# A change to a kernel

A Trainium2 kernel in raw Bass for eight cores. Each change is traced through the code before it is run; then its result is given, and at the end why.

## The inputs

From the reference program:

~~~python
D_MODEL = 1024
BATCH = 1
SEQ = 256
DEPTH = 1
MIX_WIDTH = D_MODEL
FOURIER_WIDTH = D_MODEL // 4
FOURIER_GROUPS = 4
FOURIER_GROUP_DIM = FOURIER_WIDTH // FOURIER_GROUPS
ATTN_WIDTH = MIX_WIDTH - FOURIER_WIDTH
HEAD_DIM = 64
ATTN_HEADS = ATTN_WIDTH // HEAD_DIM
IN_PROJ_WIDTH = FOURIER_WIDTH + 3 * ATTN_WIDTH
DILATED_BRANCHES = ((128, 1), (512, 4), (2048, 16))
Q_BLOCK = 128
ROPE_THETA = 10000.0
NEG_INF = -1e30
PEER_N_KEYS = 128
PEER_N_EXPERTS = PEER_N_KEYS * PEER_N_KEYS
PEER_HEADS = 8
PEER_KEY_DIM = 128
PEER_HALF = PEER_KEY_DIM // 2
PEER_TOPK = 16
TOKEN_CHUNK = 128
LN_EPS = 1e-5
DEEPNORM_ALPHA = (2.0 * DEPTH) ** 0.25
DEEPNORM_BETA = (8.0 * DEPTH) ** -0.25
kernel_name = "hymba_fnet_longnet_peer_encoder"
_drawn_inputs = setup_inputs
def setup_inputs(seed: int = 0) -> dict:
    key = jax.random.key(seed)
    ks = jax.random.split(key, 18)
    d = D_MODEL
    x = _normal(ks[0], (BATCH, SEQ, d), 1.0)
    c = _normal(ks[1], (BATCH, d), 1.0)
    positions = (jnp.arange(SEQ, dtype=jnp.int32)[None, :]
                 + jax.random.randint(ks[2], (BATCH, 1), 0, 1024, dtype=jnp.int32))
    w_ada = _normal(ks[3], (DEPTH, d, 6 * d), 0.2 * d ** -0.5)
    b_ada = _normal(ks[4], (DEPTH, 6 * d), 0.01)
    w_in = _normal(ks[5], (DEPTH, d, IN_PROJ_WIDTH), d ** -0.5)
    b_in = _normal(ks[6], (DEPTH, IN_PROJ_WIDTH), 0.01)
    w_fourier = _normal(ks[7], (DEPTH, FOURIER_GROUPS, FOURIER_GROUP_DIM, FOURIER_GROUP_DIM), FOURIER_GROUP_DIM ** -0.5)
    w_out = _normal(ks[8], (DEPTH, MIX_WIDTH, d), DEEPNORM_BETA * MIX_WIDTH ** -0.5)
    b_out = _normal(ks[9], (DEPTH, d), 0.01)
    ln1_gain = 1.0 + _normal(ks[10], (DEPTH, d), 0.02)
    ln1_bias = _normal(ks[11], (DEPTH, d), 0.02)
    w_peer_q = _normal(ks[12], (DEPTH, d, PEER_HEADS * PEER_KEY_DIM), d ** -0.5)
    peer_subkeys = _normal(ks[13], (DEPTH, PEER_HEADS, 2, PEER_N_KEYS, PEER_HALF), PEER_HALF ** -0.5)
    peer_u = _normal(ks[14], (DEPTH, PEER_N_EXPERTS, d), d ** -0.5)
    peer_v = _normal(ks[15], (DEPTH, PEER_N_EXPERTS, d), DEEPNORM_BETA)
    ln2_gain = 1.0 + _normal(ks[16], (DEPTH, d), 0.02)
    ln2_bias = _normal(ks[17], (DEPTH, d), 0.02)
    return {"x": x, "c": c, "positions": positions,
            "w_ada": w_ada, "b_ada": b_ada, "w_in": w_in, "b_in": b_in,
            "w_fourier": w_fourier, "w_out": w_out, "b_out": b_out,
            "ln1_gain": ln1_gain, "ln1_bias": ln1_bias,
            "w_peer_q": w_peer_q, "peer_subkeys": peer_subkeys,
            "peer_u": peer_u, "peer_v": peer_v,
            "ln2_gain": ln2_gain, "ln2_bias": ln2_bias}
def setup_inputs(seed=0):
    import zlib
    import numpy as np
    out = dict(_drawn_inputs(seed))
    spreads = {}
    factors = {'b_in': 3.024, 'ln2_gain': 2.86, 'ln2_bias': 2.874}
    for name, (base, spread) in spreads.items():
        noise = np.random.default_rng([zlib.crc32(name.encode()), seed]).standard_normal(out[name].shape)
        drawn = base * np.exp(spread * noise) if base else spread * noise
        out[name] = __import__('jax').numpy.asarray(drawn.astype(out[name].dtype))
    for name, factor in factors.items():
        out[name] = (out[name] * factor).astype(out[name].dtype)
    return out
~~~

## The kernel

This version passes the check below. Parts that the changes do not touch are left out, as marked.

~~~python
import math
import numpy as np
import concourse.bass as bass
from concourse import mybir
from contextlib import ExitStack
NCORES = 8
D, S = 1024, 256
KD = D // 128
OWN = S // NCORES
NJ = 128 // OWN
QC = D // NJ
FW, AW, NH, HD = 256, 768, 12, 64
NI = NH // NJ
NEXP, NK, PH, TOPK = 16384, 128, 8, 16
ALPHA = 2.0 ** 0.25
EPS = 1e-5
HEAD = [[2 * j, (8, 10, 9, 11)[j], 2 * j + 1] for j in range(NJ)]
WK, WV, WQ, WF, WEND = 0, AW, 2 * AW, 3 * AW, 3 * AW + FW
T_IDENT, T_MASK, T_SEQ, T_SUM, T_SAME, T_FREQ, T_IOTA, T_GROUP, T_END = (
    0, 128, 384, 512, 576, 704, 736, 752, 756)
R_GAIN1, R_BIAS1, R_GAIN2, R_BIAS2, R_END = (n * QC for n in range(5))
R_GATE1, R_BOUT, R_GATE2, R_SPREAD = (n * QC for n in range(4))
R_OPEN_END = R_SPREAD + 128
M_C, M_SCALE1, M_SHIFT1, M_SCALE2, M_SHIFT2, M_VALUE, M_END = 0, 8, 16, 24, 32, 40, 46
SLOTS = 18
GATHERS = 2 * TOPK
HALF = TOPK // 2
LOW_DVE = 512
def peer_encoder(nc, x, xq, pos, small, rows, open_rows, in_bias, table, chan, ada1, win, wmid, w_fourier, skt,
                 peer_u, peer_v, out):
    f32, f32r, i32, u32 = mybir.dt.float32, mybir.dt.float32r, mybir.dt.int32, mybir.dt.uint32
    ALU, ACT, AX = mybir.AluOpType, mybir.ActivationFunctionType, mybir.AxisListType
    with ExitStack() as ctx:
        base = (nc.sbuf_base + 63) // 64 * 64
        top = [0]
        def at(name, word, n, dt=f32):
            return nc.alloc_sbuf_tensor_at(name, [128, n], dt, offset=base + 4 * word)
        def new(name, n, dt=f32):
            top[0] += (n + 7) // 8 * 8
            return at(name, top[0] - (n + 7) // 8 * 8, n, dt)
        def sem(name):
            return ctx.enter_context(nc.semaphore(name))
        SLOT = [9216 * (n // 2) + 4096 * (n % 2) for n in range(8)]
        top[0] = 36864
        piece = [at(f"slot{n}", SLOT[n], 4096 + 1024 * (n % 2)) for n in range(8)]
        experts = at("experts", SLOT[4], SLOTS * D)
        STAGE = SLOT[7]
        rows4 = at("rows4", STAGE, R_END + NI * HD)
        bias_row = at("bias_row", STAGE + 1216, AW + FW)
        wfd = at("wfd", STAGE + 2240, 256)
        chans = at("chans", STAGE + 2496, 256)
        win_hi = [at(f"win_hi{q}", SLOT[2 * q], 2 * 2 * AW, f32r) for q in range(4)]
        win_lo = [at(f"win_lo{q}", SLOT[2 * q + 1], 2 * WEND, f32r) for q in range(4)]
        R1, R2, R3 = top[0], top[0] + 2048, top[0] + 4096
        top[0] += 6144
        hn = at("hn", R1, 2048)
        keys = at("keys", R1, 2 * AW)
        skT = at("skT", R1, PH * NK)
        hnT = at("hnT", R2, KD * S)
        keyT = at("keyT", R2, 6 * S)
        hT_hi = at("hT_hi", R3, KD * S, f32r)
        hT_lo = at("hT_lo", R2, KD * S, f32r)
        vals = at("vals", R3, 2 * AW)
        h2x = at("h2x", R3, KD * 128)
        prob, probT = new("prob", NI * S), new("probT", NI * S)
        wsel = at("wsel", top[0] - 2 * NI * S, GATHERS * OWN)
        mod2 = at("mod2", top[0] - 2 * NI * S, 2 * QC)
        acc, rope_w = at("acc", top[0] - 2 * NI * S, 512), at("rope_w", top[0] - 2 * NI * S + 512, 192)
        rowq, row_open = new("rowq", R_END), new("row_open", R_OPEN_END)
        xqs, x1, gate1, gate2, tq, hq = (new(n, QC) for n in ("xqs", "x1", "gate1", "gate2", "tq", "hq"))
        ht = at("ht", top[0] - 5 * QC, 2 * 2 * S)
        qr = at("qr", top[0] - 5 * QC, 2 * NI * HD)
        gtn, gt = new("gtn", KD * 64), new("gt", KD * 64)
        subs = at("subs", top[0] - 1024, 512)
        cands = at("cands", top[0] - 512, 512)
        mixT, h2T, qpT = new("mixT", KD * OWN), new("h2T", KD * OWN), new("qpT", 2 * 128)
        wcs = new("wcs", 512)
        qz = new("qz", NH * OWN)
        const = new("const", T_END)
        smalls = new("smalls", M_END)
        ones = new("ones", 128)
        csil, csilr = new("csil", 8), new("csilr", KD * OWN)
        modc, modc2 = new("modc", 16), new("modc2", 16)
        poss, posf = new("poss", 3, i32), new("posf", 3)
        rope_t = new("rope_t", 96)
        rope_cs = new("rope_cs", 192)
        stat, stat4 = new("stat", 16), new("stat4", 6 * NJ)
        eps = new("eps", 2)
        smax, ssum = new("smax", 6), new("ssum", 6)
        zt = new("zt", 128)
        subx = at("subx", R2, 512)
        candx = at("candx", R2 + 512, 256)
        onehot = at("onehot", R2 + 768, 256)
        cand8 = at("cand8", R2 + 1024, 64)
        sv, tv = new("sv", 64), new("tv", 32)
        si, tpos = new("si", 64, u32), new("tpos", 32, u32)
        sif, places = new("sif", 64), new("places", 16, u32)
        key_id, ids = new("key_id", 16), new("ids", 32, i32)
        gate, gsum, dots, act_w = new("gate", 32), new("gsum", 4), new("dots", 32), new("act_w", 32)
        assert base + 4 * top[0] <= 229376, top[0]
        PS = ctx.enter_context(nc.psum_tensor("PS", [128, 4096], f32))
        SCORE, PROBT = (7, 2, 5), (4, 1, 3)
        FLIP = (2, 5, 6, 7)
        SUB = ((0, 6), (1, 7))
        def bank(n, a=0, b=512):
            return PS[:, 512 * n + a:512 * n + b]
        group4 = const[:, T_GROUP:T_GROUP + NJ]
        stat_own, stat_quads = (a.rearrange("p (j b) -> p j b", j=NJ) for a in (stat4[:, :], bank(5, 0, 6 * NJ)))
        ident = const[:, T_IDENT:T_IDENT + 128]
        mask = const[:, T_MASK:T_MASK + S]
        seq = const[:, T_SEQ:T_SEQ + 128].rearrange("p (t n) -> p t n", t=2)
        seq_sum = const[:, T_SUM:T_SUM + 64]
        same_token = const[:, T_SAME:T_SAME + 128]
        sel4 = row_open[0:4, R_SPREAD:R_OPEN_END]
        own = const[:, T_SAME:T_SAME + OWN]
        freq = const[:, T_FREQ:T_FREQ + 32]
        iota16 = const[:, T_IOTA:T_IOTA + 16]
        hn3 = hn[:, :].rearrange("p (t d) -> p t d", t=2)
        hnT3 = hnT[:, :].rearrange("p (k t) -> p k t", k=KD)
        ht4 = ht[:, :].rearrange("p (b k t) -> p b k t", b=2, k=2)
# ... lines 121 to 127 left out
        keys3 = keys[:, :].rearrange("p (t n) -> p t n", t=2)
        keyT3 = keyT[:, :].rearrange("p (n t) -> p n t", n=6)
        vals3 = vals[:, :].rearrange("p (t n) -> p t n", t=2)
        prob3 = prob[:, :].rearrange("p (i k) -> p i k", i=NI)
        probT4 = probT[:, :].rearrange("p (i k q) -> p i k q", i=NI, k=2)
        mixT3 = mixT[:, :].rearrange("p (k t) -> p k t", k=KD)
        h2T4 = h2T[:, :].rearrange("p (b j t) -> p b j t", b=2, j=NJ)
        qz3 = qz[:, :].rearrange("p (i n) -> p i n", i=NI)
        wcs4 = wcs[:, :].rearrange("p (n c m) -> p n c m", n=2, c=2)
        wfd3 = wfd[:, :].rearrange("p (n m) -> p n m", n=2)
        skT3 = skT[:, :].rearrange("p (h k) -> p h k", h=PH)
        rope_cs4 = rope_cs[:, :].rearrange("p (a t f) -> p a t f", a=2, t=3)
        rope_w4 = rope_w[:, :].rearrange("p (a t f) -> p a t f", a=2, t=3)
        subs4 = subs[:, :].rearrange("p (s b k) -> p s b k", s=2, b=2)
        wsel3 = wsel[:, :].rearrange("p (n t) -> p n t", n=GATHERS)
        def row(n):
            return rowq[:, n:n + QC]
        def expert(n):
            return experts[:, n % SLOTS * D:(n % SLOTS + 1) * D]
        def expert_in(eng, n):
            eng.wait_ge(in_expert[n % SLOTS], 16 * (n // SLOTS + 1))
        ADA, WIN = [0, 2, 4, 6], [1, 3, 5, 7]
        OUT, GATE1, SCALE2, SHIFT2, GATE2, PEERQ = 8, 10, 12, 14, 16, 18
        ada3 = [piece[n][:, :].rearrange("p (k n) -> p k n", k=KD) for n in ADA]
        win3 = [piece[n][:, :].rearrange("p (k n) -> p k n", k=2) for n in WIN]
        def mid3(n):
            return piece[n % 8][:, 0:4096].rearrange("p (k n) -> p k n", k=4)
        in_small, in_x, in_table, in_rows, in_open, in_stage = (
            sem("in_small"), [sem("in_x0"), sem("in_x1")], sem("in_table"), sem("in_rows"),
            sem("in_open"), sem("in_stage"))
        in_wf, in_xq, in_sk, in_bias_row = sem("in_wf"), sem("in_xq"), sem("in_sk"), sem("in_bias_row")
        in_piece = [sem(f"in_piece{n}") for n in range(20)]
        in_half = [sem(f"in_half{n}") for n in range(5)]
        in_expert = [sem(f"in_expert{n}") for n in range(SLOTS)]
        stored = sem("stored")
        wf_zero, ones_ok, qz_zero, csil_ok, csilr_ok = (
            sem("wf_zero"), sem("ones_ok"), sem("qz_zero"), sem("csil_ok"), sem("csilr_ok"))
        pe_rows, rows_ok, hn_ok, pe_hnT, hnT_ok = (
            sem("pe_rows"), sem("rows_ok"), sem("hn_ok"), sem("pe_hnT"), sem("hnT_ok"))
        pe_gt, gtn_ok, pe_wcs, wcs_ok = sem("pe_gt"), sem("gtn_ok"), sem("pe_wcs"), sem("wcs_ok")
        whi_ok, wlo_dve, wlo_pool, hth_ok, htl_ok = (
            sem("whi_ok"), sem("wlo_dve"), sem("wlo_pool"), sem("hth_ok"), sem("htl_ok"))
        var_ok, root_ok, ang_ok, sin_ok = sem("var_ok"), sem("root_ok"), sem("ang_ok"), sem("sin_ok")
        acc_ok, pe_mod, mod_ok, hT_dve, hT_act, gt_ok = (
            sem("acc_ok"), sem("pe_mod"), sem("mod_ok"), sem("hT_dve"), sem("hT_act"), sem("gt_ok"))
        pe_q, pe_k, pe_v, pe_win = sem("pe_q"), sem("pe_k"), sem("pe_v"), sem("pe_win")
        rope_q, rope_k, pe_qT, qz_ok, pe_kT, kT_dve, kT_act, v_ok, zt_ok = (
            sem("rope_q"), sem("rope_k"), sem("pe_qT"), sem("qz_ok"), sem("pe_kT"), sem("kT_dve"),
            sem("kT_act"), sem("v_ok"), sem("zt_ok"))
        pe_score, smax_ok, exp_ok, norm_ok, pe_pT, pT_ok = (
            sem("pe_score"), sem("smax_ok"), sem("exp_ok"), sem("norm_ok"), sem("pe_pT"), sem("pT_ok"))
        pe_av, pe_mixa, mixa_ok, mix_ok, pe_z = (
            sem("pe_av"), sem("pe_mixa"), sem("mixa_ok"), sem("mix_ok"), sem("pe_z"))
        pe_gate, pe_mod2, mod2_ok, pe_mod2T, modc2_ok = (
            sem("pe_gate"), sem("pe_mod2"), sem("mod2_ok"), sem("pe_mod2T"), sem("modc2_ok"))
        h2x_ok = sem("h2x_ok")
        ms_ok, pe_stats, hq_ok, pe_hqT, h2T_ok = (
            sem("ms_ok"), sem("pe_stats"), sem("hq_ok"), sem("pe_hqT"), sem("h2T_ok"))
        pe_q2, q2_ok, pe_qpT, qpT_ok, pe_sub, sub_ok, pe_hrep = (
            sem("pe_q2"), sem("q2_ok"), sem("pe_qpT"), sem("qpT_ok"), sem("pe_sub"), sem("sub_ok"), sem("pe_hrep"))
        ids_ok, topv_ok, gexp_ok, dot_ok, gelu_ok, wsel_ok, pe_y = (
            sem("ids_ok"), sem("topv_ok"), sem("gexp_ok"), sem("dot_ok"), sem("gelu_ok"), sem("wsel_ok"), sem("pe_y"))
        final_ok = sem("final_ok")
        dve_chain, topk_chain, pool_chain = sem("dve_chain"), sem("topk_chain"), sem("pool_chain")
        block = ctx.enter_context(nc.Block())
        @block.sync
        def _(sp):
            for t in range(2):
                sp.dma_start(hn3[:, t, :], x[t]).then_inc(in_x[t], 16)
            sp.dma_start(smalls[:, :], small).then_inc(in_small, 16)
            sp.dma_start(poss[:, :], pos).then_inc(in_small, 16)
            sp.dma_start(const[:, :], table).then_inc(in_table, 16)
            for n in (*range(16), PEERQ, PEERQ + 1, GATE2, GATE2 + 1):
                slot = piece[n % 8]
                if n == 7:
                    sp.wait_ge(pe_wcs, 1)
                if n in (8, 10, 12, 14):
                    sp.wait_ge(pe_win, (n - 8) // 2 + 1)
                if n == PEERQ:
                    sp.wait_ge(pe_gate, 1)
                if n == GATE2:
                    sp.wait_ge(pe_z, 1)
                if n in ADA:
                    sp.dma_start(slot[:, :], ada1[n // 2]).then_inc(in_piece[n], 16)
                elif n in WIN:
                    sp.dma_start(slot[:, 0:WEND], win[n // 2, :, 0:WEND]).then_inc(in_half[n // 2], 16)
                    sp.dma_start(slot[:, WEND:], win[n // 2, :, WEND:]).then_inc(in_piece[n], 16)
                elif n == PEERQ + 1:
                    sp.dma_start(slot[:, 0:2048], wmid[n - 8, :, 0:2048]).then_inc(in_half[4], 16)
                    sp.dma_start(slot[:, 2048:4096], wmid[n - 8, :, 2048:4096]).then_inc(in_piece[n], 16)
                else:
                    sp.dma_start(slot[:, 0:4096], wmid[n - 8]).then_inc(in_piece[n], 16)
                if n == PEERQ + 1:
                    sp.wait_ge(pe_kT, 4)
                    sp.dma_start(skT[:, :], skt).then_inc(in_sk, 16)
            sp.wait_ge(final_ok, 1)
            sp.dma_start(out, hq[:, :]).then_inc(stored, 16)
            sp.wait_ge(stored, 16)
        @block.gpsimd
        def _(pool):
            pool.memset(wfd[:, :], 0.0).then_inc(wf_zero, 1)
            pool.memset(qz[:, :], 0.0).then_inc(qz_zero, 1)
            pool.wait_ge(wf_zero, 1)
            for g in range(4):
                h0 = (g % 2) * 64
                pool.dma_start(wfd3[h0:h0 + 64, g // 2, h0:h0 + 64], w_fourier[g]).then_inc(in_wf, 16)
            count = [0]
            def link(ins):
                count[0] += 1
                ins.then_inc(pool_chain, 1)
                pool.wait_ge(pool_chain, count[0])
            pool.wait_ge(in_small, 32)
            pool.wait_ge(in_table, 16)
            link(pool.tensor_copy(posf[:, :], poss[:, :]))
            for t in range(3):
                for a in range(2):
                    last = pool.tensor_scalar(rope_w4[:, a, t, :], freq, posf[:, t:t + 1], None, ALU.mult)
            link(last)
            TURN = 2.0 * math.pi
            C1 = 6.28125
            C2 = float(np.float32(np.round((TURN - C1) * 2 ** 21) / 2 ** 21))
            C3 = float(np.float32(TURN - C1 - C2))
            ROUND = 12582912.0
            for a, lead in ((0, 0.25), (1, 0.0)):
                w, n = rope_w[:, 96 * a:96 * a + 96], rope_cs[:, 96 * a:96 * a + 96]
                link(pool.tensor_scalar(n, w, 1.0 / TURN, lead, ALU.mult, ALU.add))
                link(pool.tensor_scalar(n, n, ROUND, None, ALU.add))
                link(pool.tensor_scalar(n, n, ROUND, None, ALU.subtract))
                for part in (C1, C2, C3):
                    link(pool.tensor_scalar(rope_t[:, :], n, -part, None, ALU.mult))
                    link(pool.tensor_tensor(w, w, rope_t[:, :], ALU.add))
                if a == 0:
                    link(pool.tensor_scalar(w, w, math.pi / 2, None, ALU.add))
                lim = 3.1415925
                link(pool.tensor_scalar(w, w, -lim, lim, ALU.max, ALU.min))
            pool.tensor_copy(posf[:, :], poss[:, :]).then_inc(ang_ok, 1)
            for q in range(4):
                for kk in range(2):
                    pool.wait_ge(whi_ok, 2 * q + kk + 1)
                    c = slice(LOW_DVE, 2 * AW)
                    pool.tensor_tensor(lo3[q][:, kk, c], win3[q][:, kk, c], hi3[q][:, kk, c].bitcast(f32),
                                       ALU.subtract).then_inc(wlo_pool, 1)
            for n in range(2 * GATHERS):
                if n < GATHERS and n % HALF == 0:
                    pool.wait_ge(ids_ok, n // HALF + 1)
                before = n - SLOTS
                if before >= 0:
                    pool.wait_ge(*((dot_ok, before + 1) if before < GATHERS else (pe_y, before - GATHERS + 1)))
                r = n % GATHERS
                pool.indirect_dma_start(expert(n), None, peer_u if n < GATHERS else peer_v,
                                        bass.IndirectOffsetOnAxis(ap=ids[:, r:r + 1], axis=0))\
                    .then_inc(in_expert[n % SLOTS], 16)
        @block.scalar
        def _(act):
            act.dma_start(bias_row[0:1, :], in_bias).then_inc(in_bias_row, 16)
            act.dma_start(rows4[0:4, :], rows).then_inc(in_rows, 16)
            act.dma_start(row_open[0:4, :], open_rows).then_inc(in_open, 16)
            act.dma_start(chans[:, :], chan).then_inc(in_stage, 16)
            act.dma_start(xqs[:, :], xq).then_inc(in_xq, 16)
            act.wait_ge(in_small, 32)
            act.activation(csil[:, :], smalls[:, M_C:M_C + 8], ACT.Silu).then_inc(csil_ok, 1)
            roots = [0]
            def root():
                roots[0] += 1
                act.wait_ge(var_ok, roots[0])
                act.activation(stat[:, 14:15], stat[:, 13:14], ACT.Sqrt, bias=eps[:, 0:1]).then_inc(root_ok, 1)
            root()
            root()
            act.wait_ge(pe_rows, 1)
# ... lines 297 to 303 left out
            def upper_weights(q, kk):
                act.wait_ge(acc_ok, q + 1)
                act.wait_ge(*((in_half[q], 16) if kk == 0 else (in_piece[WIN[q]], 16)))
                act.activation(hi3[q][:, kk, :], win3[q][:, kk, 0:2 * AW], ACT.Copy).then_inc(whi_ok, 1)
# ... lines 308 to 326 left out
            act.wait_ge(pe_qT, 1)
            act.wait_ge(qz_zero, 1)
            act.activation(qz3[0:64, 0, :], bank(7, 0, 128)[0:64, :], ACT.Copy)
            act.activation(qz3[64:128, 1, 64:128], bank(7, 64, 128)[64:128, :], ACT.Copy)
# ... lines 331 to 361 left out
            act.wait_ge(pe_q2, 1)
            act.activation(tq[:, :], bank(2, 0, QC), ACT.Copy).then_inc(q2_ok, 1)
            act.wait_ge(pe_qpT, 1)
            act.activation(qpT[:, :], bank(4, 0, 256), ACT.Copy).then_inc(qpT_ok, 1)
# ... lines 366 to 380 left out
        def _(dve):
            count = {}
            def link(ins, signal=None):
                s = dve_chain if signal is None else signal
                count[id(s)] = count.get(id(s), 0) + 1
                ins.then_inc(s, 1)
                dve.wait_ge(s, count[id(s)])
            roots, means = [0], [0]
            def inverse_root():
                roots[0] += 1
                dve.wait_ge(root_ok, roots[0])
                link(dve.reciprocal(stat[:, 15:16], stat[:, 14:15]))
            def normalise_tile(t):
                for n in range(2):
                    link(dve.bn_stats(stat[:, 6 * n:6 * n + 6], hn3[:, t, 512 * n:512 * n + 512]))
                link(dve.bn_aggr(stat[:, 12:14], stat[:, 0:12].rearrange("p (a b) -> p a b", a=2)), var_ok)
                inverse_root()
                link(dve.tensor_scalar(hn3[:, t, :], hn3[:, t, :], stat[:, 12:13], stat[:, 15:16],
                                       ALU.subtract, ALU.mult), hn_ok)
            def quad_statistics(src):
                link(dve.bn_stats(stat[:, 0:6], src))
                link(dve.tensor_tensor(stat_own, stat[:, 0:6].unsqueeze(1).to_broadcast([128, NJ, 6]),
                                       group4.unsqueeze(2).to_broadcast([128, NJ, 6]), ALU.mult), ms_ok)
                means[0] += 1
                dve.wait_ge(pe_stats, means[0])
                link(dve.bn_aggr(stat[:, 12:14], stat_quads), var_ok)
            def weigh(q):
                dve.wait_ge(in_piece[ADA[q]], 16)
                if q >= 1:
                    dve.wait_ge(pe_mod, q)
                w = ada3[q]
                link(dve.tensor_scalar(acc[:, :], w[:, 0, :], csil[:, 0:1], None, ALU.mult))
                for k in range(1, KD):
                    link(dve.scalar_tensor_tensor(acc[:, :], w[:, k, :], csil[:, k:k + 1], acc[:, :],
                                                  ALU.mult, ALU.add), acc_ok if k == KD - 1 else None)
            def lower_weights(q, kk):
                dve.wait_ge(whi_ok, 2 * q + kk + 1)
                c = slice(0, LOW_DVE)
                dve.tensor_tensor(lo3[q][:, kk, c], win3[q][:, kk, c], hi3[q][:, kk, c].bitcast(f32),
                                  ALU.subtract).then_inc(wlo_dve, 1)
            def rotate(src, dst, tmp, n, t):
                s3, d3 = (a.rearrange("p (n two f) -> p n two f", two=2, f=32) for a in (src, dst))
                t3 = tmp.rearrange("p (n two f) -> p n two f", two=2, f=32)
                cs, sn = (rope_cs4[:, a, t, :].unsqueeze(1).to_broadcast([128, n, 32]) for a in range(2))
                dve.tensor_tensor(t3[:, :, 0, :], s3[:, :, 1, :], sn, ALU.mult)
                dve.tensor_tensor(t3[:, :, 1, :], s3[:, :, 0, :], sn, ALU.mult)
                dve.tensor_tensor(d3[:, :, 0, :], s3[:, :, 0, :], cs, ALU.mult)
                link(dve.tensor_tensor(d3[:, :, 1, :], s3[:, :, 1, :], cs, ALU.mult))
                link(dve.tensor_tensor(d3[:, :, 0, :], d3[:, :, 0, :], t3[:, :, 0, :], ALU.subtract))
                return dve.tensor_tensor(d3[:, :, 1, :], d3[:, :, 1, :], t3[:, :, 1, :], ALU.add)
            dve.memset(eps[:, :], EPS)
            link(dve.memset(ones[:, :], 1.0), ones_ok)
            for t in range(2):
                dve.wait_ge(in_x[t], 16)
                normalise_tile(t)
            dve.wait_ge(csil_ok, 1)
            dve.tensor_copy(csilr3, csil[:, :].unsqueeze(2).to_broadcast([128, KD, OWN])).then_inc(csilr_ok, 1)
            for q in range(4):
                weigh(q)
                dve.wait_ge(pe_mod, q + 1)
                k = 2 * q
                dve.scalar_tensor_tensor(modc[:, k:k + 2], bank(7, 4 * q, 4 * q + 2), 1.0,
                                         smalls[:, M_SCALE1 + k:M_SCALE1 + k + 2], ALU.add, ALU.add)
                link(dve.tensor_tensor(modc[:, 8 + k:10 + k], bank(7, 4 * q + 2, 4 * q + 4),
                                       smalls[:, M_SHIFT1 + k:M_SHIFT1 + k + 2], ALU.add), mod_ok)
                dve.wait_ge(hnT_ok, 4)
                if q >= 2:
# ... lines 448 to 478 left out
                dve.wait_ge(exp_ok, i + 1)
                link(dve.reciprocal(ssum[:, 3 + i:4 + i], ssum[:, i:i + 1]))
                dve.tensor_scalar(prob3[:, i, :], prob3[:, i, :], ssum[:, 3 + i:4 + i], None, ALU.mult)\
                    .then_inc(norm_ok, 1)
            dve.wait_ge(pe_av, 1)
            dve.tensor_tensor(mixT3[:, 2:8, :], bank(0, 0, 192).rearrange("p (k t) -> p k t", k=6),
                              smalls[:, M_VALUE:M_VALUE + 6].unsqueeze(2).to_broadcast([128, 6, OWN]),
                              ALU.add).then_inc(mix_ok, 1)
            dve.wait_ge(rows_ok, 1)
            dve.wait_ge(in_xq, 16)
            dve.wait_ge(pe_gate, 1)
            link(dve.tensor_scalar(gate1[:, :], bank(1, QC, 2 * QC), 1.0, None, ALU.add))
            dve.wait_ge(pe_z, 1)
            link(dve.tensor_tensor(hq[:, :], bank(5, QC, 2 * QC), gate1[:, :], ALU.mult))
            link(dve.scalar_tensor_tensor(x1[:, :], xqs[:, :], ALPHA, hq[:, :], ALU.mult, ALU.add))
            quad_statistics(x1[:, :])
            link(dve.scalar_tensor_tensor(x1[:, :], x1[:, :], stat[:, 12:13], row(R_GAIN1), ALU.subtract, ALU.mult))
            inverse_root()
            link(dve.scalar_tensor_tensor(x1[:, :], x1[:, :], stat[:, 15:16], row(R_BIAS1), ALU.mult, ALU.add))
            quad_statistics(x1[:, :])
            inverse_root()
            link(dve.tensor_scalar(hq[:, :], x1[:, :], stat[:, 12:13], stat[:, 15:16], ALU.subtract, ALU.mult), hq_ok)
            dve.wait_ge(pe_mod2T, 1)
            col = bank(7, 0, 512)[:, 0:512].rearrange("p (m b j t) -> p m b j t", m=2, b=2, j=NJ)
            m2 = modc2[:, :].rearrange("p (m b j) -> p m b j", m=2, b=2)
            sm = smalls[:, M_SCALE2:M_SCALE2 + 16].rearrange("p (m b j) -> p m b j", m=2, b=2)
            dve.scalar_tensor_tensor(m2[:, 0], col[:, 0, :, :, 0], 1.0, sm[:, 0], ALU.add, ALU.add)
            link(dve.tensor_tensor(m2[:, 1], col[:, 1, :, :, 0], sm[:, 1], ALU.add), modc2_ok)
# ... lines 507 to 512 left out
            def signal(ins):
                done[0] += 1
                ins.then_inc(topk_chain, 1)
                return done[0]
            def each(op, lists, after):
                n = []
                for a, one in enumerate(lists):
                    if after:
                        dve.wait_ge(topk_chain, after[a])
                    n.append(signal(op(*one)))
                return n
            def first8(lists):
                n = each(lambda v, x, best, where: dve.max(best[:, 0:8], v), lists, None)
                n = each(lambda v, x, best, where: dve.max_index(where[:, 0:8], best[:, 0:8], v), lists, n)
                dve.wait_ge(topk_chain, n[-1])
            def next8(lists):
                n = each(lambda v, x, best, where: dve.match_replace(x, best[:, 0:8], v, -3.0e38), lists, None)
                n = each(lambda v, x, best, where: dve.max(best[:, 8:16], x), lists, n)
                n = each(lambda v, x, best, where: dve.max_index(where[:, 8:16], best[:, 8:16], x), lists, n)
                dve.wait_ge(topk_chain, n[-1])
            def sums(b, cand, width):
                n0 = 32 * b
                c3 = cand.rearrange("p (a b) -> p a b", a=width)
                link(dve.tensor_tensor(c3, sv[:, n0:n0 + width].unsqueeze(2).to_broadcast([128, width, width]),
                                       sv[:, n0 + 16:n0 + 16 + width].unsqueeze(1).to_broadcast([128, width, width]),
                                       ALU.add))
# ... lines 539 to 576 left out
            def weights(b):
                dve.wait_ge(gelu_ok, b + 1)
                r = slice(16 * b, 16 * b + 16)
                link(dve.tensor_tensor(act_w[:, r], act_w[:, r], gate[:, r], ALU.mult))
                dve.tensor_tensor(wsel3[:, r, :], act_w[:, r].unsqueeze(2).to_broadcast([128, TOPK, OWN]),
                                  own.unsqueeze(1).to_broadcast([128, TOPK, OWN]), ALU.mult).then_inc(wsel_ok, 1)
# ... lines 583 to 592 left out
            link(dve.tensor_scalar(gate2[:, :], bank(3, 0, QC), 1.0, None, ALU.add))
            link(dve.tensor_scalar(x1[:, :], x1[:, :], ALPHA, None, ALU.mult))
            dve.wait_ge(pe_y, GATHERS)
            link(dve.tensor_tensor(hq[:, :], bank(2, 0, QC), gate2[:, :], ALU.mult))
            link(dve.tensor_tensor(x1[:, :], x1[:, :], hq[:, :], ALU.add))
            quad_statistics(x1[:, :])
            link(dve.scalar_tensor_tensor(x1[:, :], x1[:, :], stat[:, 12:13], row(R_GAIN2), ALU.subtract, ALU.mult))
            inverse_root()
            dve.scalar_tensor_tensor(hq[:, :], x1[:, :], stat[:, 15:16], row(R_BIAS2), ALU.mult, ALU.add)\
                .then_inc(final_ok, 1)
        @block.tensor
        def _(pe):
            mm = pe.matmul
            def flip(dst, src):
                return pe.transpose(dst, src, ident)
            def quad(n, a=0, j=0):
                return PS[32 * j:32 * j + 32, 512 * n + a:512 * n + a + QC]
            pe.wait_ge(ones_ok, 1)
            pe.wait_ge(in_bias_row, 16)
            for t in range(2):
                for n in range(0, AW, 512):
                    e = min(n + 512, AW)
                    mm(PS[:, 1536 * t + n:1536 * t + e], ones[0:1, :], bias_row[0:1, n:e], start=True, stop=False,
                       skip_group_check=True)
            pe.wait_ge(in_table, 16)
            pe.wait_ge(in_rows, 16)
            pe.wait_ge(in_open, 16)
            for n in range(0, R_END, 512):
                last = mm(PS[:, 3072 + n:3072 + n + 512], sel4, rows4[0:4, n:n + 512], start=True, stop=True)
            last.then_inc(pe_rows, 1)
            for t in range(2):
                pe.wait_ge(hn_ok, t + 1)
                for k in range(KD):
                    if t == 0 and k == 4:
                        pe.wait_ge(rows_ok, 1)
                    last = flip(bank(FLIP[k // 2], (k % 2) * S + t * 128, (k % 2) * S + t * 128 + 128),
                                hn3[:, t, 128 * k:128 * k + 128])
                    if t == 1 and k % 2 == 1:
                        last.then_inc(pe_hnT, 1)
            pe.wait_ge(hnT_ok, 4)
            mm(bank(6, 0, NI * HD), sel4, rows4[0:4, R_END:R_END + NI * HD], start=True, stop=False,
               skip_group_check=True)
            for n in range(2):
                mm(bank(6, 192 + 64 * n, 256 + 64 * n), bias_row[0:1, AW + 128 * n:AW + 128 * n + 128],
                   const[0:1, T_SUM:T_SUM + 64], start=False, stop=False, skip_group_check=True)
            pe.wait_ge(in_wf, 64)
            pe.wait_ge(in_stage, 16)
            for n in range(2):
                for c in range(2):
                    last = mm(bank(5, 256 * n + 128 * c, 256 * n + 128 * c + 128), chans[:, 128 * c:128 * c + 128],
                              wfd3[:, n, :], start=True, stop=True)
            last.then_inc(pe_wcs, 1)
            def mod_columns(q):
                pe.wait_ge(acc_ok, q + 1)
                for a in range(4):
                    last = mm(bank(7, 4 * q + a, 4 * q + a + 1), acc[:, 128 * a:128 * a + 128], ones[:, 0:1],
                              start=True, stop=True)
                last.then_inc(pe_mod, 1)
            mod_columns(0)
            for k in range(KD):
                for t in range(2):
                    last = mm(bank(2, 64 * k, 64 * k + 64), hn3[:, t, 128 * k:128 * k + 128], seq[:, t, :],
                              start=t == 0, stop=t == 1)
            last.then_inc(pe_gt, 1)
            for q in range(4):
                w, end = win3[q], q == 3
                def tokens(kk, ns):
                    for t in range(2):
                        for n in ns:
                            tok, c = slice(128 * t, 128 * t + 128), slice(512 * n, 512 * n + 512)
                            k = 2 * q + kk
                            products = ((hT_hi3, hi3[q]), (hT_hi3, lo3[q]), (hT_lo3, hi3[q]))
                            for i, (h, weights) in enumerate(products):
                                last = mm(bank(3 * t + n), h[:, k, tok], weights[:, kk, c],
                                          start=n == 2 and k == 0 and i == 0, stop=k == KD - 1 and i == 2,
                                          skip_group_check=True)
                    return last
# ... lines 670 to 720 left out
            def by_cond(k):
                return csilr3[:, k, :]
            def key_pairs(pairs, b, tiles):
                for n in pairs:
                    for t in tiles:
                        last = flip(bank(b, (n % 2) * S + 128 * t, (n % 2) * S + 128 * t + 128),
                                    keys3[:, t, 128 * n:128 * n + 128])
                last.then_inc(pe_kT, 1)
            pe.wait_ge(rope_k, 1)
            key_pairs((0, 1), 0, (0,))
            pe.wait_ge(csilr_ok, 1)
            pe.wait_ge(v_ok, 1)
            quad_product(GATE1, by_cond, 1, QC, None, R_GATE1, chunks=range(4))
# ... lines 734 to 774 left out
            def stats_of_quads(n):
                pe.wait_ge(ms_ok, n)
                mm(stat_quads, same_token, stat_own, start=True, stop=True).then_inc(pe_stats, 1)
# ... lines 778 to 804 left out
            pe.wait_ge(qpT_ok, 1)
            pe.wait_ge(in_sk, 16)
            for b in range(2):
                for s in range(2):
# ... lines 809 to 828 left out
            stats_of_quads(3)
def constant_table(core):
    tab = np.zeros((128, T_END), np.float64)
    p = np.arange(128)
    tab[:, T_IDENT:T_IDENT + 128] = np.eye(128)
    token = (OWN * core + np.arange(S)) % S
    own = OWN * core + p % OWN
    off = token[None, :] - own[:, None]
    n = np.zeros(off.shape)
    for window, dil in ((128, 1), (512, 4), (2048, 16)):
        n += (off % dil == 0) & (np.abs(off) <= window // 2)
    tab[:, T_MASK:T_MASK + S] = np.where(n > 0, np.log(np.maximum(n, 1)), -1e30) * HD ** 0.5
    ang = 2 * np.pi * ((token[:, None] * (OWN * core + np.arange(OWN))[None, :]) % S) / S
    both = np.concatenate([np.cos(ang), -np.sin(ang)], 1) / math.sqrt(S * HD)
    tab[:, T_SEQ:T_SEQ + 128] = both.reshape(2, 128, 64).transpose(1, 0, 2).reshape(128, 128)
    tab[:, T_SUM:T_SUM + 64] = both.sum(0)[None, :]
    same = p[:, None] % OWN == p[None, :] % OWN
    tab[:, T_SAME:T_SAME + 128] = same
    tab[:, T_GROUP:T_GROUP + NJ] = p[:, None] // OWN == np.arange(NJ)[None, :]
    tab[:, T_FREQ:T_FREQ + 32] = (np.float32(10000.0) ** (-np.arange(32, dtype=np.float32) / np.float32(32)))
    tab[:, T_IOTA:T_IOTA + 16] = np.arange(16)
    return tab.astype(np.float32)
def channel_table():
    tab = np.zeros((128, 256), np.float64)
    c = np.arange(64)
    ang = 2 * np.pi * (np.outer(c, c) % 64) / 64
    for k, m in enumerate((np.cos(ang), np.sin(ang))):
        for g in range(2):
            tab[64 * g:64 * g + 64, 128 * k + 64 * g:128 * k + 64 * g + 64] = m
    return tab.astype(np.float32)
def kernel(x, c, positions, w_ada, b_ada, w_in, b_in, w_fourier, w_out, b_out, ln1_gain, ln1_bias, w_peer_q,
# ... lines 860 to 863 left out
        peer_subkeys, peer_u, peer_v, ln2_gain, ln2_bias = (
            np.asarray(a) for a in (x, c, positions, w_ada, b_ada, w_in, b_in, w_fourier, w_out, b_out, ln1_gain,
                                    ln1_bias, w_peer_q, peer_subkeys, peer_u, peer_v, ln2_gain, ln2_bias))
    ada, bada, bin_ = w_ada[0], b_ada[0], b_in[0]
    def columns(v):
        return v.reshape(KD, 128).T
    def pairs(v):
        return v.reshape(NJ, 2, 128).transpose(2, 1, 0).reshape(128, KD)
    small = np.ascontiguousarray(np.concatenate(
        [columns(c[0]), columns(bada[D:2 * D]), columns(bada[0:D]), pairs(bada[4 * D:5 * D]),
         pairs(bada[3 * D:4 * D]), bin_[FW + 2 * AW:].reshape(6, 128).T], 1))
    heads = np.array(HEAD).reshape(-1)
    q_order = FW + (heads[:, None] * HD + np.arange(HD)[None, :]).reshape(-1)
    rows = np.ascontiguousarray(np.concatenate(
        [v.reshape(NJ, QC) for v in (ln1_gain[0], ln1_bias[0], ln2_gain[0], ln2_bias[0])] +
        [bin_[q_order].reshape(NJ, NI * HD)], 1))
    spread = np.float32(np.arange(NJ)[:, None] == np.arange(128)[None, :] // OWN)
    open_rows = np.ascontiguousarray(np.concatenate(
        [v.reshape(NJ, QC) for v in (bada[2 * D:3 * D], b_out[0], bada[5 * D:6 * D])] + [spread], 1))
    in_bias = np.ascontiguousarray(np.concatenate([bin_[FW + AW:FW + 2 * AW], bin_[0:FW]])[None, :])
    order = np.concatenate([np.arange(FW + AW, FW + 3 * AW), q_order, np.arange(FW)])
    win = np.ascontiguousarray(w_in[0][:, order].reshape(4, 2, 128, WEND).transpose(0, 2, 1, 3)).reshape(4, 128, -1)
    first = np.concatenate([ada[:, D:2 * D].reshape(D, 4, QC), ada[:, 0:D].reshape(D, 4, QC)], 2)
    ada1 = np.ascontiguousarray(first.reshape(KD, 128, 4, 2 * QC).transpose(2, 1, 0, 3)).reshape(4, 128, -1)
    mats = [w_out[0], ada[:, 2 * D:3 * D], ada[:, 4 * D:5 * D], ada[:, 3 * D:4 * D], ada[:, 5 * D:6 * D], w_peer_q[0]]
    wmid = np.ascontiguousarray(np.stack(mats).reshape(6, 2, 4, 128, D).transpose(0, 1, 3, 2, 4)).reshape(12, 128, -1)
    skt = np.ascontiguousarray(peer_subkeys[0].transpose(1, 3, 0, 2)).reshape(128, PH * NK)
    shared = {"small": small, "rows": rows, "open_rows": open_rows, "in_bias": in_bias, "chan": channel_table(),
              "ada1": ada1, "win": win, "wmid": wmid, "w_fourier": np.ascontiguousarray(w_fourier[0]), "skt": skt,
              "peer_u": np.ascontiguousarray(peer_u[0]), "peer_v": np.ascontiguousarray(peer_v[0])}
    in_maps = []
    for core in range(NCORES):
        token = (OWN * core + np.arange(S)) % S
        own = slice(OWN * core, OWN * core + OWN)
        xr = np.ascontiguousarray(x[0][token].reshape(2, 128, D))
        xq = np.ascontiguousarray(x[0, own].reshape(OWN, NJ, QC).transpose(1, 0, 2)).reshape(128, QC)
        pos = np.ascontiguousarray(np.concatenate(
            [positions[0][token].reshape(2, 128).T, np.tile(positions[0, own], NJ)[:, None]], 1))
        in_maps.append({"x": xr, "xq": xq, "pos": pos, "table": constant_table(core), **shared})
    nc = bacc.Bacc("TRN2", target_bir_lowering=False, num_devices=NCORES)
    names = ["x", "xq", "pos", "small", "rows", "open_rows", "in_bias", "table", "chan", "ada1", "win", "wmid",
             "w_fourier", "skt", "peer_u", "peer_v"]
    args = [nc.dram_tensor(n, in_maps[0][n].shape, mybir.dt.from_np(in_maps[0][n].dtype), kind="ExternalInput").ap()
            for n in names]
    out = nc.dram_tensor("out", (128, QC), mybir.dt.float32, kind="ExternalOutput").ap()
    peer_encoder(nc, *args, out)
    r = run_bass_kernel_spmd(nc, in_maps, core_ids=list(range(NCORES)))
    parts = [r.results[n]["out"].reshape(NJ, OWN, QC).transpose(1, 0, 2).reshape(OWN, D) for n in range(NCORES)]
    return np.concatenate(parts, 0)[None]
~~~

## The check

Each version is built for the chip and then run in the instruction-level simulator with its race detector on. The run must end, and the outputs must be finite and agree with the reference within bounds. A version can fail by a data race, a semaphore race, a deadlock, NaN or inf, wrong values, a read of memory that it has not written, or a refusal by the build. The simulator fills memory that was never written with NaN and refuses most reads of bytes that still belong to an earlier tile.

## Change 1, to the kernel above

~~~diff
--- before.py
+++ after.py
@@ -22,11 +22,12 @@
 R_GATE1, R_BOUT, R_GATE2, R_SPREAD = (n * QC for n in range(4))
 R_OPEN_END = R_SPREAD + 128
 M_C, M_SCALE1, M_SHIFT1, M_SCALE2, M_SHIFT2, M_VALUE, M_END = 0, 8, 16, 24, 32, 40, 46
+K_TABLE, K_SMALL, K_POS, K_XQ, K_END = 0, T_END + 4, T_END + M_END + 6, T_END + M_END + 14, T_END + M_END + 14 + QC
 SLOTS = 18
 GATHERS = 2 * TOPK
 HALF = TOPK // 2
 LOW_DVE = 512
-def peer_encoder(nc, x, xq, pos, small, rows, open_rows, in_bias, table, chan, ada1, win, wmid, w_fourier, skt,
+def peer_encoder(nc, x, pack, rows, open_rows, in_bias, chan, ada1, win, wmid, skt,
                  peer_u, peer_v, out):
     f32, f32r, i32, u32 = mybir.dt.float32, mybir.dt.float32r, mybir.dt.int32, mybir.dt.uint32
     ALU, ACT, AX = mybir.AluOpType, mybir.ActivationFunctionType, mybir.AxisListType
@@ -49,6 +50,7 @@
         bias_row = at("bias_row", STAGE + 1216, AW + FW)
         wfd = at("wfd", STAGE + 2240, 256)
         chans = at("chans", STAGE + 2496, 256)
+        wf_chan = at("wf_chan", STAGE + 2240, 512)
         win_hi = [at(f"win_hi{q}", SLOT[2 * q], 2 * 2 * AW, f32r) for q in range(4)]
         win_lo = [at(f"win_lo{q}", SLOT[2 * q + 1], 2 * WEND, f32r) for q in range(4)]
         R1, R2, R3 = top[0], top[0] + 2048, top[0] + 4096
@@ -67,7 +69,7 @@
         mod2 = at("mod2", top[0] - 2 * NI * S, 2 * QC)
         acc, rope_w = at("acc", top[0] - 2 * NI * S, 512), at("rope_w", top[0] - 2 * NI * S + 512, 192)
         rowq, row_open = new("rowq", R_END), new("row_open", R_OPEN_END)
-        xqs, x1, gate1, gate2, tq, hq = (new(n, QC) for n in ("xqs", "x1", "gate1", "gate2", "tq", "hq"))
+        x1, gate1, gate2, tq, hq = (new(n, QC) for n in ("x1", "gate1", "gate2", "tq", "hq"))
         ht = at("ht", top[0] - 5 * QC, 2 * 2 * S)
         qr = at("qr", top[0] - 5 * QC, 2 * NI * HD)
         gtn, gt = new("gtn", KD * 64), new("gt", KD * 64)
@@ -76,12 +78,14 @@
         mixT, h2T, qpT = new("mixT", KD * OWN), new("h2T", KD * OWN), new("qpT", 2 * 128)
         wcs = new("wcs", 512)
         qz = new("qz", NH * OWN)
-        const = new("const", T_END)
-        smalls = new("smalls", M_END)
+        K0 = top[0]
+        packed = new("packed", K_END)
+        const, smalls = at("const", K0 + K_TABLE, T_END), at("smalls", K0 + K_SMALL, M_END)
+        poss, xqs = at("poss", K0 + K_POS, 3, i32), at("xqs", K0 + K_XQ, QC)
         ones = new("ones", 128)
         csil, csilr = new("csil", 8), new("csilr", KD * OWN)
         modc, modc2 = new("modc", 16), new("modc2", 16)
-        poss, posf = new("poss", 3, i32), new("posf", 3)
+        posf = new("posf", 3)
         rope_t = new("rope_t", 96)
         rope_cs = new("rope_cs", 192)
         stat, stat4 = new("stat", 16), new("stat4", 6 * NJ)
@@ -152,16 +156,14 @@
         win3 = [piece[n][:, :].rearrange("p (k n) -> p k n", k=2) for n in WIN]
         def mid3(n):
             return piece[n % 8][:, 0:4096].rearrange("p (k n) -> p k n", k=4)
-        in_small, in_x, in_table, in_rows, in_open, in_stage = (
-            sem("in_small"), [sem("in_x0"), sem("in_x1")], sem("in_table"), sem("in_rows"),
-            sem("in_open"), sem("in_stage"))
-        in_wf, in_xq, in_sk, in_bias_row = sem("in_wf"), sem("in_xq"), sem("in_sk"), sem("in_bias_row")
+        in_x, in_pack, in_rows, in_open, in_stage = (
+            sem("in_x"), sem("in_pack"), sem("in_rows"), sem("in_open"), sem("in_stage"))
+        in_sk, in_bias_row = sem("in_sk"), sem("in_bias_row")
         in_piece = [sem(f"in_piece{n}") for n in range(20)]
         in_half = [sem(f"in_half{n}") for n in range(5)]
         in_expert = [sem(f"in_expert{n}") for n in range(SLOTS)]
         stored = sem("stored")
-        wf_zero, ones_ok, qz_zero, csil_ok, csilr_ok = (
-            sem("wf_zero"), sem("ones_ok"), sem("qz_zero"), sem("csil_ok"), sem("csilr_ok"))
+        ones_ok, qz_zero, csil_ok, csilr_ok = sem("ones_ok"), sem("qz_zero"), sem("csil_ok"), sem("csilr_ok")
         pe_rows, rows_ok, hn_ok, pe_hnT, hnT_ok = (
             sem("pe_rows"), sem("rows_ok"), sem("hn_ok"), sem("pe_hnT"), sem("hnT_ok"))
         pe_gt, gtn_ok, pe_wcs, wcs_ok = sem("pe_gt"), sem("gtn_ok"), sem("pe_wcs"), sem("wcs_ok")
@@ -192,11 +194,8 @@
         block = ctx.enter_context(nc.Block())
         @block.sync
         def _(sp):
-            for t in range(2):
-                sp.dma_start(hn3[:, t, :], x[t]).then_inc(in_x[t], 16)
-            sp.dma_start(smalls[:, :], small).then_inc(in_small, 16)
-            sp.dma_start(poss[:, :], pos).then_inc(in_small, 16)
-            sp.dma_start(const[:, :], table).then_inc(in_table, 16)
+            sp.dma_start(hn[:, :], x).then_inc(in_x, 16)
+            sp.dma_start(packed[:, :], pack).then_inc(in_pack, 16)
             for n in (*range(16), PEERQ, PEERQ + 1, GATE2, GATE2 + 1):
                 slot = piece[n % 8]
                 if n == 7:
@@ -225,19 +224,13 @@
             sp.wait_ge(stored, 16)
         @block.gpsimd
         def _(pool):
-            pool.memset(wfd[:, :], 0.0).then_inc(wf_zero, 1)
             pool.memset(qz[:, :], 0.0).then_inc(qz_zero, 1)
-            pool.wait_ge(wf_zero, 1)
-            for g in range(4):
-                h0 = (g % 2) * 64
-                pool.dma_start(wfd3[h0:h0 + 64, g // 2, h0:h0 + 64], w_fourier[g]).then_inc(in_wf, 16)
             count = [0]
             def link(ins):
                 count[0] += 1
                 ins.then_inc(pool_chain, 1)
                 pool.wait_ge(pool_chain, count[0])
-            pool.wait_ge(in_small, 32)
-            pool.wait_ge(in_table, 16)
+            pool.wait_ge(in_pack, 16)
             link(pool.tensor_copy(posf[:, :], poss[:, :]))
             for t in range(3):
                 for a in range(2):
@@ -282,9 +275,8 @@
             act.dma_start(bias_row[0:1, :], in_bias).then_inc(in_bias_row, 16)
             act.dma_start(rows4[0:4, :], rows).then_inc(in_rows, 16)
             act.dma_start(row_open[0:4, :], open_rows).then_inc(in_open, 16)
-            act.dma_start(chans[:, :], chan).then_inc(in_stage, 16)
-            act.dma_start(xqs[:, :], xq).then_inc(in_xq, 16)
-            act.wait_ge(in_small, 32)
+            act.dma_start(wf_chan[:, :], chan).then_inc(in_stage, 16)
+            act.wait_ge(in_pack, 16)
             act.activation(csil[:, :], smalls[:, M_C:M_C + 8], ACT.Silu).then_inc(csil_ok, 1)
             roots = [0]
             def root():
@@ -431,7 +423,7 @@
             dve.memset(eps[:, :], EPS)
             link(dve.memset(ones[:, :], 1.0), ones_ok)
             for t in range(2):
-                dve.wait_ge(in_x[t], 16)
+                dve.wait_ge(in_x, 16)
                 normalise_tile(t)
             dve.wait_ge(csil_ok, 1)
             dve.tensor_copy(csilr3, csil[:, :].unsqueeze(2).to_broadcast([128, KD, OWN])).then_inc(csilr_ok, 1)
@@ -485,7 +477,7 @@
                               smalls[:, M_VALUE:M_VALUE + 6].unsqueeze(2).to_broadcast([128, 6, OWN]),
                               ALU.add).then_inc(mix_ok, 1)
             dve.wait_ge(rows_ok, 1)
-            dve.wait_ge(in_xq, 16)
+            dve.wait_ge(in_pack, 16)
             dve.wait_ge(pe_gate, 1)
             link(dve.tensor_scalar(gate1[:, :], bank(1, QC, 2 * QC), 1.0, None, ALU.add))
             dve.wait_ge(pe_z, 1)
@@ -614,7 +606,7 @@
                     e = min(n + 512, AW)
                     mm(PS[:, 1536 * t + n:1536 * t + e], ones[0:1, :], bias_row[0:1, n:e], start=True, stop=False,
                        skip_group_check=True)
-            pe.wait_ge(in_table, 16)
+            pe.wait_ge(in_pack, 16)
             pe.wait_ge(in_rows, 16)
             pe.wait_ge(in_open, 16)
             for n in range(0, R_END, 512):
@@ -635,7 +627,6 @@
             for n in range(2):
                 mm(bank(6, 192 + 64 * n, 256 + 64 * n), bias_row[0:1, AW + 128 * n:AW + 128 * n + 128],
                    const[0:1, T_SUM:T_SUM + 64], start=False, stop=False, skip_group_check=True)
-            pe.wait_ge(in_wf, 64)
             pe.wait_ge(in_stage, 16)
             for n in range(2):
                 for c in range(2):
@@ -887,22 +878,31 @@
     ada1 = np.ascontiguousarray(first.reshape(KD, 128, 4, 2 * QC).transpose(2, 1, 0, 3)).reshape(4, 128, -1)
     mats = [w_out[0], ada[:, 2 * D:3 * D], ada[:, 4 * D:5 * D], ada[:, 3 * D:4 * D], ada[:, 5 * D:6 * D], w_peer_q[0]]
     wmid = np.ascontiguousarray(np.stack(mats).reshape(6, 2, 4, 128, D).transpose(0, 1, 3, 2, 4)).reshape(12, 128, -1)
+    wf_chan = np.zeros((128, 512), np.float32)
+    for g in range(4):
+        h0 = (g % 2) * 64
+        wf_chan[h0:h0 + 64, 128 * (g // 2) + h0:128 * (g // 2) + h0 + 64] = w_fourier[0, g]
+    wf_chan[:, 256:512] = channel_table()
     skt = np.ascontiguousarray(peer_subkeys[0].transpose(1, 3, 0, 2)).reshape(128, PH * NK)
-    shared = {"small": small, "rows": rows, "open_rows": open_rows, "in_bias": in_bias, "chan": channel_table(),
-              "ada1": ada1, "win": win, "wmid": wmid, "w_fourier": np.ascontiguousarray(w_fourier[0]), "skt": skt,
+    shared = {"rows": rows, "open_rows": open_rows, "in_bias": in_bias, "chan": wf_chan,
+              "ada1": ada1, "win": win, "wmid": wmid, "skt": skt,
               "peer_u": np.ascontiguousarray(peer_u[0]), "peer_v": np.ascontiguousarray(peer_v[0])}
     in_maps = []
     for core in range(NCORES):
         token = (OWN * core + np.arange(S)) % S
         own = slice(OWN * core, OWN * core + OWN)
-        xr = np.ascontiguousarray(x[0][token].reshape(2, 128, D))
+        xr = np.ascontiguousarray(x[0][token].reshape(2, 128, D).transpose(1, 0, 2)).reshape(128, 2 * D)
         xq = np.ascontiguousarray(x[0, own].reshape(OWN, NJ, QC).transpose(1, 0, 2)).reshape(128, QC)
         pos = np.ascontiguousarray(np.concatenate(
             [positions[0][token].reshape(2, 128).T, np.tile(positions[0, own], NJ)[:, None]], 1))
-        in_maps.append({"x": xr, "xq": xq, "pos": pos, "table": constant_table(core), **shared})
+        pack = np.zeros((128, K_END), np.float32)
+        pack[:, K_TABLE:K_TABLE + T_END] = constant_table(core)
+        pack[:, K_SMALL:K_SMALL + M_END] = small
+        pack[:, K_POS:K_POS + 3] = np.ascontiguousarray(pos, np.int32).view(np.float32)
+        pack[:, K_XQ:K_XQ + QC] = xq
+        in_maps.append({"x": xr, "pack": pack, **shared})
     nc = bacc.Bacc("TRN2", target_bir_lowering=False, num_devices=NCORES)
-    names = ["x", "xq", "pos", "small", "rows", "open_rows", "in_bias", "table", "chan", "ada1", "win", "wmid",
-             "w_fourier", "skt", "peer_u", "peer_v"]
+    names = ["x", "pack", "rows", "open_rows", "in_bias", "chan", "ada1", "win", "wmid", "skt", "peer_u", "peer_v"]
     args = [nc.dram_tensor(n, in_maps[0][n].shape, mybir.dt.from_np(in_maps[0][n].dtype), kind="ExternalInput").ap()
             for n in names]
     out = nc.dram_tensor("out", (128, QC), mybir.dt.float32, kind="ExternalOutput").ap()
~~~

### Trace

1. Hunks, in order.
- Constants `K_TABLE` to `K_END`; signature loses `xq, pos, small, table, w_fourier` and gains `pack`.
- New `wf_chan` at `STAGE + 2240`, 512 words.
- `xqs` leaves the six-tensor row. `packed` arrives, with `const`, `smalls`, `poss`, `xqs` as views of it.
- Semaphores `in_small`, `in_table`, `in_xq`, `in_wf`, `wf_zero` go; `in_pack` comes; `in_x` becomes one semaphore.
- SP: one DMA for x, one for `pack`.
- Pool: `wfd` memset and four DMAs removed; waits merged.
- ACT: `chan` DMA fills `wf_chan`; the `xq` DMA goes.
- DVE: `in_x` and `in_pack` waits. PE: `in_pack`; the `in_wf` wait goes.
- Host: builds `wf_chan`, relays x, builds `pack`, new `names`.

2. Do the packed fields overlap? `T_END` is 756, `M_END` is 46, QC is 256. `K_SMALL` = 760, `K_POS` = 756+46+6 = 808, `K_XQ` = 756+46+14 = 816, `K_END` = 1072. Table occupies 0 to 755, small 760 to 805, pos 808 to 810, xq 816 to 1071. They are disjoint, and the device views use the same four constants as the host writes.

3. Does the removal of `xqs` shift the overlays computed from `top[0]`? `ht` and `qr` start at `top[0] - 5*QC` after `x1, gate1, gate2, tq, hq`. Formerly six tensors stood there, and five back from the end was `x1`; now five tensors stand there and five back is again `x1`. `ht` needs 1024 words of 1280, `qr` 384. `subs` and `cands` are taken after `gtn` and `gt`, unchanged. `wsel`, `mod2`, `acc`, `rope_w` are set before this row. No overlay reaches a new neighbour.

4. Space: removed `xqs` 256, `const` 756 rounded to 760, `smalls` 46 rounded to 48, `poss` 3 rounded to 8, in all 1072 words. Added `packed` is 1072, already a multiple of 8. The `at` views do not move `top[0]`. The assert sees the same number as in the passing version.

5. Who writes the view bytes? Only `sp.dma_start(packed[:, :], pack).then_inc(in_pack, 16)`. The Trainium skill, on DMA, says that only the full 16 means all the data landed. Readers:
- Pool: `pool.wait_ge(in_pack, 16)` precedes the `poss` copy and every `freq` read.
- ACT: the same wait precedes the `smalls` read for Silu, so its later reads follow too.
- PE: the wait precedes `flip` with `ident`, and `seq`.
- DVE: the first printed need is `smalls` after `csil_ok`; `csil_ok` comes from the ACT instruction after its own `in_pack` wait, so the DMA is ordered before it. The same link covers later `mask`, `group4`, `iota16` and `own`. `xqs` additionally has `dve.wait_ge(in_pack, 16)`.
Could DVE read `const` before `csil_ok`? Before that point it does only memsets and `normalise_tile`, which touches `hn3`, `stat` and no table. Every engine is covered, and the one increment per semaphore leaves no ambiguity.

6. Does anything write into `packed` later? `xqs` used to be a private tensor and is still only read, in `scalar_tensor_tensor(x1, xqs, ALPHA, hq)`. The slots, R1 to R3, and the prob overlays lie below `K0`. No printed overlay covers it.

7. Are the position bits preserved? The host does `np.ascontiguousarray(pos, np.int32).view(np.float32)`, shape [128, 3], assigned float32 to float32. The DMA is f32 to f32, so no cast arises, and SP as an HWDGE issuer is legal for a plain copy. Positions below 1280 are subnormal patterns, finite. `poss` is declared i32 at the same offset (word 808, 4-byte aligned), so `tensor_copy(posf, poss)` converts integers as before. No arithmetic touches the f32 reading of these words.

8. x: hn is [128, 2048] and the host array is `reshape(2,128,D).transpose(1,0,2)` flattened to [128, 2048]. Column t*1024+d of partition p is token 128t+p, which is what `hn3` "p (t d)" reads. DVE waits `in_x` at 16 on t=0 and again on t=1. The second wait is already satisfied; the one DMA increments 16 and covers both halves. In-place normalising of t=0 cannot meet an incoming write for t=1, since the whole DMA has landed.

9. `wf_chan`: words 2240 to 2751 of STAGE; `wfd` is 2240 to 2495 and `chans` 2496 to 2751, exactly the two halves. It follows `bias_row` (1216 to 2239) and fits slot 7's 5120 words. Host, g=0: h0=0, rows 0 to 63, columns 0 to 63. g=1: h0=64, rows 64 to 127, columns 64 to 127. g=2: rows 0 to 63, columns 128 to 191. g=3: rows 64 to 127, columns 192 to 255. Device `wfd3[h0, g//2, h0]` with m=128 is column 128*(g//2)+h0, identical. Off-diagonal blocks come as host zeros, so dropping the memset leaves no unwritten bytes. Columns 256 to 511 are `channel_table()`.

10. Does PE still wait for `wfd`? `pe.wait_ge(in_stage, 16)` stands before the four matmuls reading `wfd3` and `chans`, and `in_stage` is incremented only by the joint DMA. The overwrite of slot 7 is guarded by `sp.wait_ge(pe_wcs, 1)`, signalled on the last of those matmuls; the Trainium skill on TensorE says matmuls complete in program order.

11. Pool neighbours: `qz` memset now sits directly before the `in_pack` wait and the `posf` copy, disjoint from it. `qz_zero` still signals it, and ACT waits `qz_zero` before writing `qz3`. `count` and `pool_chain` start unaffected. Removing the SWDGE loads leaves no waiter on `wf_zero` in the printed lines.

12. Any cycle? SP issues both loads first with no wait; ACT issues its four loads before waiting `in_pack`. Nothing that feeds `in_pack` or `in_stage` waits on an engine.

13. Argument order: names `x, pack, rows, open_rows, in_bias, chan, ada1, win, wmid, skt, peer_u, peer_v` match the signature, and each key exists in `in_maps`. `w_fourier` is among the `np.asarray` results, so `w_fourier[0, g]` is 64 by 64. Left-out lines cannot be inspected for the retired names; no printed line still uses one.

14. Weighing: no fault found. The riskiest new access is the DVE reading table and small values without its own early wait; `dve.wait_ge(csil_ok, 1)`, behind ACT's `act.wait_ge(in_pack, 16)`, closes it. The i32 view over f32 words is second, closed by the bit-preserving host view and uncast DMA. The forecast is a pass.

Verdict before the run: it passes the check (chance of passing: 95 in 100).

### Result

The version read memory that it had not written, or went out of bounds.

~~~text
RuntimeError: Attempt to read data for sbuf tensor smalls_106 (id: 63) accessed memory that's potentially conflicting with
  - packed_104 (line 38, 
~~~

## Trying a fix

The message, cut after "line 38,", says that a read of `smalls_106` met memory potentially conflicting with `packed_104`. The change loads the bytes through `packed[:, :]`, but declares `smalls` as another tensor at `K0 + K_SMALL`, word 760 of that allocation. ACT waits for `in_pack`, then its Silu reads `smalls`, a tensor nothing writes. Offsets and waits agree; the tensor that holds the bytes is not the one read. The older overlays shown are written under the name they are read by. The allocation lines of `const`, `smalls`, `poss` and `xqs` set this off, and `wfd` and `chans` repeat the slip under `wf_chan`. A repair can make each reader an access pattern of the tensor that the DMA fills. Slices do that and keep the joint loads; separate DMAs would undo the change. `poss` needs a bitcast to i32.

~~~diff
--- before.py
+++ after.py
@@ -49,7 +49,6 @@
         rows4 = at("rows4", STAGE, R_END + NI * HD)
         bias_row = at("bias_row", STAGE + 1216, AW + FW)
-        wfd = at("wfd", STAGE + 2240, 256)
-        chans = at("chans", STAGE + 2496, 256)
         wf_chan = at("wf_chan", STAGE + 2240, 512)
+        wfd, chans = wf_chan[:, 0:256], wf_chan[:, 256:512]
         win_hi = [at(f"win_hi{q}", SLOT[2 * q], 2 * 2 * AW, f32r) for q in range(4)]
         win_lo = [at(f"win_lo{q}", SLOT[2 * q + 1], 2 * WEND, f32r) for q in range(4)]
@@ -79,8 +78,7 @@
         wcs = new("wcs", 512)
         qz = new("qz", NH * OWN)
-        K0 = top[0]
         packed = new("packed", K_END)
-        const, smalls = at("const", K0 + K_TABLE, T_END), at("smalls", K0 + K_SMALL, M_END)
-        poss, xqs = at("poss", K0 + K_POS, 3, i32), at("xqs", K0 + K_XQ, QC)
+        const, smalls = packed[:, K_TABLE:K_TABLE + T_END], packed[:, K_SMALL:K_SMALL + M_END]
+        poss, xqs = packed[:, K_POS:K_POS + 3].bitcast(i32), packed[:, K_XQ:K_XQ + QC]
         ones = new("ones", 128)
         csil, csilr = new("csil", 8), new("csilr", KD * OWN)
~~~

All six readers become patterns of `packed` or `wf_chan`, the tensors that the two DMAs write. Addresses, space total, semaphores and counts stay. The kernel already slices and rearranges such patterns, and bitcasts f32r ones. New risks are the bitcast of a three-word slice to i32 and a left-out line that needs a tensor rather than a pattern. Both look small; a pass is expected. Chance of passing: 90 in 100.

The patched version passed the check.

The run confirms that slices of `packed` and `wf_chan` clear the refusal; it says nothing of a chip, where the patched version was not run. The program does the same as before, with the same addresses, waits and DMAs, so the patch only quiets the check. It gives up nothing of the change. The `wf_chan` hunk was not tested alone. That the refused read was the Silu one is likely: the message names no instruction.

## Why change 1 failed

The rule that decides the case is in the check's own text: the simulator "refuses most reads of bytes that still belong to an earlier tile". Ownership goes by the tensor that the write names, not by the address. Before the change `smalls`, `const`, `poss`, `xqs` and `chans` were each loaded under their own name, and `wfd` by its own memset and DMAs.

On a chip only addresses and semaphores count, and the printed code orders the load before its reads: only the checker objects.

The trace in hindsight. Step 5 went wrong. It asked "Who writes the view bytes?", answered `sp.dma_start(packed[:, :], pack)`, and then tested only waits; step 2 had settled that the offsets agree. It assumed that a write through `packed` counts as a write of the four tensors laid over it, which the check printed above does not grant.

Steps 9 and 10 repeat the slip for `wf_chan`, written under that name and read through `wfd3` and `chans`. The patched version mends both places at once, so no run shows the second refusal by itself. Step 6's "No printed overlay covers it" overlooks the four `at` tensors that lie over `packed`, though it is true that nothing printed writes there later. Step 7 has the bits right, but its `tensor_copy(posf, poss)` reads through the same split. Step 14 named the `i32` view as a risk, but only for its bits; its "no fault found" and its forecast of a pass rest on step 5 and were wrong for this check.

Step 8's phrase about an incoming write holds; steps 3 and 4 recount correctly (1072 words out and in).

To carry over. When a change merges loads into one buffer, check that every reader uses a slice of the tensor that the load names; a second `alloc_sbuf_tensor_at` over the same bytes is another owner to this simulator, however right the offsets and waits are.
